# A change to a kernel

A Trainium2 kernel in Tile for eight cores. Each change is traced through the code before it is run; then its result is given, and at the end why.

## The inputs

From the reference program:

~~~python
D_MODEL = 1024
BATCH = 1
SEQ = 256
DEPTH = 2
GRID_W = 64
CTX_LEN = 256
NA_HEADS = 8
HEAD_DIM = 64
NA_WIDTH = NA_HEADS * HEAD_DIM
WIN_H_MAX = 8
WIN_W = 16
QBLK_W = 16
KBLK_W = QBLK_W + WIN_W
ROPE_THETA = 100.0
HY_WIDTH = 512
HY_ORDER = 2
HY_SHORT = 3
HY_BANDS = 16
HY_EMB = 1 + 2 * HY_BANDS
HY_FILTER_HIDDEN = 64
HY_SIN_FREQ = 1.0
HY_MAX_DECAY = math.log(1e-2) / 0.3
HY_MIN_DECAY = math.log(1e-2) / 1.5
N_BRANCH = 2
IN_COLS = 3 * NA_WIDTH + (HY_ORDER + 1) * HY_WIDTH + N_BRANCH * D_MODEL
N_GROUPS = 4
EXPERTS_PER_GROUP = 8
N_EXPERTS = N_GROUPS * EXPERTS_PER_GROUP
TOP_K = 2
D_EXPERT = 256
EPS = 1e-6
F32 = jnp.float32
kernel_name = 'hybrid_natten_hyena_hmoe_block'
_drawn_inputs = setup_float32
def setup_float32(seed: int = 0) -> dict:
    key = jax.random.key(0)
    ks = list(jax.random.split(key, 40))
    cnt = [0]
    def nrm(shape, scale):
        k = ks[cnt[0]]
        cnt[0] += 1
        return scale * jax.random.normal(k, shape, F32)
    D = D_MODEL
    G, E, F = N_GROUPS, EXPERTS_PER_GROUP, D_EXPERT
    return {
        'x': nrm((BATCH, SEQ, D), 1.0),
        'c': nrm((BATCH, D), 1.0),
        'ctx': nrm((BATCH, CTX_LEN, D), 1.0),
        'c_ctx': nrm((D,), 1.0),
        'ada_w': nrm((DEPTH, D, 6 * D), 0.5 * D ** -0.5),
        'ada_b': nrm((DEPTH, 6 * D), 0.02),
        'norm_mix': 1.0 + nrm((DEPTH, D), 0.05),
        'norm_ffn': 1.0 + nrm((DEPTH, D), 0.05),
        'w_in': nrm((DEPTH, D, IN_COLS), D ** -0.5),
        'q_norm': 1.0 + nrm((DEPTH, HEAD_DIM), 0.05),
        'k_norm': 1.0 + nrm((DEPTH, HEAD_DIM), 0.05),
        'rpb': nrm((DEPTH, NA_HEADS, 2 * WIN_H_MAX - 1, 2 * WIN_W - 1), 0.1),
        'short_w': nrm((DEPTH, HY_SHORT, (HY_ORDER + 1) * HY_WIDTH), 0.5),
        'short_b': nrm((DEPTH, (HY_ORDER + 1) * HY_WIDTH), 0.02),
        'flt_w1': nrm((DEPTH, HY_EMB, HY_FILTER_HIDDEN), HY_EMB ** -0.5),
        'flt_b1': nrm((DEPTH, HY_FILTER_HIDDEN), 0.1),
        'flt_w2': nrm((DEPTH, HY_FILTER_HIDDEN, HY_FILTER_HIDDEN), HY_FILTER_HIDDEN ** -0.5),
        'flt_b2': nrm((DEPTH, HY_FILTER_HIDDEN), 0.1),
        'flt_w3': nrm((DEPTH, HY_FILTER_HIDDEN, 2 * HY_ORDER * HY_WIDTH), HY_FILTER_HIDDEN ** -0.5),
        'hy_skip': nrm((DEPTH, HY_ORDER, HY_WIDTH), 1.0),
        'w_br_a': nrm((DEPTH, NA_WIDTH, D), NA_WIDTH ** -0.5),
        'w_br_b': nrm((DEPTH, HY_WIDTH, D), HY_WIDTH ** -0.5),
        'w_out': nrm((DEPTH, D, D), D ** -0.5),
        'w_group': nrm((DEPTH, D, G), D ** -0.5),
        'b_group': nrm((DEPTH, G), 0.01),
        'w_router': nrm((DEPTH, D, G * E), D ** -0.5),
        'b_router': nrm((DEPTH, G * E), 0.01),
        'moe_w1': nrm((DEPTH, G, E, D, F), D ** -0.5),
        'moe_w3': nrm((DEPTH, G, E, D, F), D ** -0.5),
        'moe_w2': nrm((DEPTH, G, E, F, D), F ** -0.5),
    }
def setup_float32(seed=0):
    import zlib
    import numpy as np
    out = dict(_drawn_inputs(seed))
    spreads = {}
    factors = {'q_norm': 8.0,
     'k_norm': 8.0,
     'rpb': 23.03,
     'short_b': 6.476,
     'flt_b1': 5.444,
     'flt_b2': 4.581,
     'b_group': 7.448,
     'b_router': 5.667}
    for name, (base, spread) in spreads.items():
        noise = np.random.default_rng([zlib.crc32(name.encode()), seed]).standard_normal(out[name].shape)
        drawn = base * np.exp(spread * noise) if base else spread * noise
        out[name] = jnp.asarray(drawn.astype(out[name].dtype))
    for name, factor in factors.items():
        out[name] = (out[name] * factor).astype(out[name].dtype)
    return out
def setup_inputs():
    return {k: jnp.asarray(v).astype(jnp.bfloat16) for k, v in setup_float32(0).items()}
~~~

## The kernel

This version passes the check below. Parts that the changes do not touch are left out, as marked.

~~~python
import math
import numpy as np
import ml_dtypes
import concourse.bass as bass
from concourse import mybir
from concourse.kernels.custom_comms.mesh import tile_mesh_allgather_device, tile_mesh_alltoall_device
BF = mybir.dt.bfloat16
HF = mybir.dt.float16
F32 = mybir.dt.float32
U32 = mybir.dt.uint32
ACT = mybir.ActivationFunctionType
ALU = mybir.AluOpType
AX = mybir.AxisListType
G = [list(range(8))]
EPS = 1e-6
CORES = ("core_a", "core_b", "hbm")
def input_shard_spec():
    return {
        "ada_w": (None, None, CORES),
        "ada_b": (None, CORES),
        "rpb": (None, CORES, None, None),
        "moe_w1": (None, None, CORES, None, None),
        "moe_w3": (None, None, CORES, None, None),
        "moe_w2": (None, None, CORES, None, None),
    }
def _consts():
    bf = ml_dtypes.bfloat16
    c = {}
    t = np.arange(256)
    w = 2 * np.pi * (t + 0.5) / 512.0
    ang = np.outer(t, w)
    C, S = np.cos(ang), np.sin(ang)
# ... lines 33 to 37 left out
    tt = pos / 255.0
    ww = 2 * np.pi * pos / 256.0
    f = np.linspace(1e-4, 15, 16)
    z = np.concatenate([tt[:, None], np.cos(f[None] * ww[:, None]), -np.sin(f[None] * ww[:, None])], -1)
    c["zT"] = np.ascontiguousarray(z.T).astype(np.float32)
    dmin, dmax = math.log(1e-2) / 1.5, math.log(1e-2) / 0.3
    deltas = np.abs(np.linspace(dmin, dmax, 512))
    dec = np.exp(-tt[:, None] * deltas[None])
# ... lines 46 to 62 left out
    m = np.tile(m[::-1], (2, 4))
# ... lines 64 to 77 left out
def kernel(tc, ins, outs):
    nc = tc.nc
    out = outs[0]
    V, A, PE, GP, SP = nc.vector, nc.scalar, nc.tensor, nc.gpsimd, nc.sync
    C = {k: nc.inline_tensor(v, name="c_" + k) for k, v in _consts().items()}
# ... lines 83 to 90 left out
    def ps(shape, dt=F32):
        return psp.tile(shape, dt, name="ps", tag="ps")
    def ct(shape, dt, name):
        return const.tile(shape, dt, name=name)
    def load_const(name, shape, dt, eng):
        t = ct(shape, dt, "k_" + name)
        eng.dma_start(out=t[:], in_=C[name][:])
        return t
    def gate(dst, src):
        GP.tensor_copy(dst, src)
    W = {}
    def warm(x, n):
        w = min(512, x.shape[1])
        p = ps([128, w])
        for _ in range(n):
            PE.matmul(p[:], x[:, 0:128], x[:, 0:w], start=True, stop=True)
    ENG = mybir.EngineType
# ... lines 108 to 110 left out
    def load_ada(l, after=None):
        t = wp.tile([128, 8, 768], BF, name="ada%d" % l, tag="wo")
        if after is not None:
            gate(t[0:1, 0, 0:1], after)
        for q in range(2):
            SP.dma_start(out=t[:, q * 4:(q + 1) * 4, :], in_=ins["ada_w"][l, q * 512:(q + 1) * 512, :].rearrange("(k p) c -> p k c", p=128))
        W["ada", l] = t
    def win_piece(l, g):
        src = ins["w_in"][l].rearrange("(k p) c -> p k c", p=128)
        t = W["win", l]
        if g < 6:
            SP.dma_start(out=t[:, :, g * 64:(g + 1) * 64], in_=src[:, :, bass.ds(pid * 64 + g * 512, 64)])
        else:
            g -= 6
            SP.dma_start(out=t[:, :, 384 + g * 128:512 + g * 128], in_=src[:, :, bass.ds(pid * 128 + 3072 + g * 1024, 128)])
    def alloc_win(l):
        W["win", l] = wp.tile([128, 8, 640], BF, name="win%d" % l, tag="win")
    def rsqrt_act(dst, mean):
        A.activation(dst, mean, ACT.Ln, bias=eps[:])
        A.activation(dst, dst, ACT.Exp, scale=-0.5)
    def ln_exp_tables():
        tc.keep_in_program_order(A.preload_act_table_set("natural_log_exp_and_others"))
    def rsqrt(dst, mean):
        V.tensor_scalar(dst, mean, EPS, None, ALU.add)
        GP.tensor_tensor(dst, dst, mhalf[:, 0:dst.shape[1]], ALU.pow)
    eps = ct([128, 1], F32, "eps")
    V.memset(eps[:], EPS)
    mhalf = ct([128, 4], F32, "mhalf")
    V.memset(mhalf[:], -0.5)
    rowsA = ct([32, 128], BF, "rowsA")
    rowsB = ct([64, 128], BF, "rowsB")
    V.memset(rowsB[:], 0.0)
    onesb = ct([128, 128], BF, "onesb")
    V.memset(onesb[:], 1.0)
    iota1h = ct([128, 64], HF, "iota1h")
    onesf = ct([128, 128], F32, "onesf")
    V.memset(onesf[:], 1.0)
    SP.dma_start(out=rowsA[0:8, :], in_=ins["c"][0].rearrange("(k p) -> k p", p=128))
    A.dma_start(out=rowsA[8:16, :], in_=ins["c_ctx"].rearrange("(k p) -> k p", p=128))
    identb = load_const("identb", [128, 128], BF, A)
    A.dma_start(out=rowsA[16:28, :], in_=ins["ada_b"].rearrange("l (j p) -> (l j) p", p=128))
    identh = load_const("identh", [128, 128], HF, A)
    xt = []
    for s, nm in enumerate(("x", "ctx")):
        t = big.tile([128, 2, 1024], BF, name="xt%d" % s, tag=("yp0", "cwb")[s])
        SP.dma_start(out=t[:], in_=ins[nm][0].rearrange("(i p) d -> p i d", p=128))
        xt.append(t)
    load_ada(0)
    zT = load_const("zT", [33, 256], F32, GP)
    fw1 = ct([33, 2, 64], BF, "fw1b")
    GP.dma_start(out=fw1[:], in_=ins["flt_w1"].rearrange("l k c -> k l c"))
    fb = ct([64, 2, 2], BF, "fb")
    for j in range(2):
        GP.dma_start(out=fb[:, j, :], in_=ins["flt_b%d" % (j + 1)].rearrange("l p -> p l"), allow_slow_non_contiguous=True)
    fw2 = ct([64, 2, 64], BF, "fw2b")
    GP.dma_start(out=fw2[:], in_=ins["flt_w2"].rearrange("l k c -> k l c"))
    GP.dma_start(out=rowsB[0:16, :], in_=ins["norm_mix"].rearrange("l (k p) -> (l k) p", p=128))
    GP.dma_start(out=rowsB[16:32, :], in_=ins["norm_ffn"].rearrange("l (k p) -> (l k) p", p=128))
    swr = ins["short_w"].rearrange("l k c -> (l k) c")
    for row, c0, off in ((32, 0, 0), (32, 64, 512), (38, 64, 1024)):
        SP.dma_start(out=rowsB[row:row + 6, c0:c0 + 64], in_=swr[:, bass.ds(pid * 64 + off, 64)])
    for row, c0, off in ((44, 0, 0), (44, 64, 512), (46, 64, 1024)):
        SP.dma_start(out=rowsB[row:row + 2, c0:c0 + 64], in_=ins["short_b"][:, bass.ds(pid * 64 + off, 64)])
    alloc_win(0)
    for g in range(3):
        win_piece(0, g)
    wr = ct([128, 2, 8, 40], BF, "wr")
    br = ct([1, 2, 40], BF, "br")
    V.memset(wr[:, :, :, 4:8], 0.0)
    V.memset(br[:, :, 4:8], -1e30)
    ss0 = ct([128, 4], F32, "ss0")
    xh = big.tile([128, 8, 2, 256], HF, name="xh", tag="ev")
    fw1f = ct([33, 2, 64], F32, "fw1f")
    fbf = ct([64, 2, 2], F32, "fbf")
    fw2f = ct([64, 2, 64], F32, "fw2f")
    FH = ct([64, 2, 256], F32, "FH")
    TB = ct([128, 48], F32, "TB")
    MA, MOD = {}, {}
    def x_square(n):
        sq = wk.tile([128, 1024], BF, name="sq0", tag="sq0", bufs=2)
        A.activation(sq[:], xt[n // 2][:, n % 2, :], ACT.Square, scale=1.0 / 32, accum_out=ss0[:, n:n + 1])
    def x_scale(n):
        xn = wk.tile([128, 1024], HF, name="xn0", tag="xn0", bufs=2)
        V.tensor_scalar(xn[:], xt[n // 2][:, n % 2, :], ss0[:, n:n + 1], None, ALU.mult)
        return xn
    def x_turn(n, xn):
        pt = ps([128, 8, 128], HF)
        for k in range(8):
            PE.transpose(pt[:, k, :], xn[:, k * 128:(k + 1) * 128], identh[:])
        (V.tensor_copy if n % 2 == 0 else A.copy)(xh[:, :, n // 2, (n % 2) * 128:(n % 2 + 1) * 128], pt[:])
    def mod_mm(l, k0, k1):
        p = ps([128, 6, 2])
        for j in range(6):
            for k in range(k0, k1):
                PE.matmul(p[:, j], W["ada", l][:, k, j * 128:(j + 1) * 128], csil[:, :, k], start=(k == k0), stop=(k == k1 - 1))
        return p
    def mod_bias(l):
        return TA[:, 16 + 6 * l:22 + 6 * l].unsqueeze(2).to_broadcast([128, 6, 2])
    def mod_tiles(l):
        MA[l] = ct([128, 8, 12], F32, "moda%d" % l)
        return ct([128, 6, 2], F32, "modc%d" % l), MA[l]
    def mod_finish(l):
        m = MA[l][:].rearrange("p r (j s) -> p (r j) s", s=2)
        r = {}
        for w, (ish, isc, nm) in enumerate(((0, 1, "1"), (3, 4, "2"))):
            a = ct([128, 8, 2], F32, "A%s%d" % (nm, l))
            V.scalar_tensor_tensor(a[:], m[:, isc * 8:isc * 8 + 8, :], 1.0,
                                   TB[:, w * 16 + l * 8:w * 16 + l * 8 + 8].unsqueeze(2).to_broadcast([128, 8, 2]), ALU.add, ALU.mult)
            r["A" + nm] = a[:]
            r["B" + nm] = m[:, ish * 8:ish * 8 + 8, :]
            if l == 0 and w == 0:
                yield r
        g1 = ct([128, 8, 2], F32, "G1h%d" % l)
        V.tensor_scalar(g1[:], m[:, 16:24, :], 0.5, None, ALU.mult)
        r["G1"] = g1[:]
        r["G2"] = m[:, 40:48, :]
        MOD[l] = r
        yield r
    MG = 12582912.0
    def filter_mm(j, rhs):
        p = ps([64, 2, 256])
        for l in range(2):
            PE.matmul(p[:, l], (fw1f, fw2f)[j][:, l, :], rhs(l), start=True, stop=True)
        x = wk.tile([64, 2, 256], F32, name="fx", tag="u1")
        for l in range(2):
            V.tensor_scalar(x[:, l], p[:, l], fbf[:, j, l:l + 1], None, ALU.add)
        return x
    def filter_red1(x, eng):
        km = big.tile([64, 2, 256], F32, name="fk", tag="nxa")
        eng.tensor_scalar(km[:], x[:], 1.0 / (2 * math.pi), MG, ALU.mult, ALU.add)
        return km
    def filter_red2(x, km, eng):
        eng.tensor_scalar(km[:], km[:], MG, -2 * math.pi, ALU.subtract, ALU.mult)
        eng.tensor_tensor(x[:], x[:], km[:], ALU.add)
        eng.tensor_scalar(x[:], x[:], 3.1415925, -3.1415925, ALU.min, ALU.max)
    e0 = ExitStack()
    mc0, ma0 = mod_tiles(0)
    cc0 = e0.enter_context(tc.collective(replica_groups=G, shared_outs=[ma0[:]], sems=1))
    pA = ps([128, 32], BF)
    PE.transpose(pA[:, 0:28], rowsA[0:28, :], identb[0:28, 0:28])
    TA = ct([128, 28], F32, "TA")
    V.tensor_copy(TA[:], pA[:, 0:28])
    x_square(0)
    th = ct([128, 16], F32, "cth")
    A.activation(th[:], TA[:, 0:16], ACT.Tanh, scale=0.5)
    V.tensor_scalar(th[:], th[:], 1.0, 0.5, ALU.add, ALU.mult)
    csil = ct([128, 2, 8], BF, "csil")
    V.tensor_tensor(csil[:].rearrange("p s k -> p (s k)"), th[:], TA[:, 0:16], ALU.mult)
    V.tensor_copy(fw1f[:], fw1[:])
    for n in range(1, 4):
        x_square(n)
    rsqrt(ss0[:, 0:2], ss0[:, 0:2])
    xn0, xn1 = x_scale(0), x_scale(1)
    V.tensor_copy(fbf[:], fb[:])
    fx = filter_mm(0, lambda l: zT[:])
    rsqrt(ss0[:, 2:4], ss0[:, 2:4])
    km = filter_red1(fx, GP)
    p = mod_mm(0, 0, 4)
    V.tensor_tensor(mc0[:], p[:], mod_bias(0), ALU.add)
    x_turn(0, xn0)
    xn2 = x_scale(2)
    p = mod_mm(0, 4, 8)
    V.tensor_tensor(mc0[:], p[:], mc0[:], ALU.add)
    inc = cc0.remote_dma_broadcast_einops(ma0[:], mc0[:].rearrange("p j s -> p (j s)"), remote_sem=cc0.sems[0], repeat="R p f -> S p R f")
    cc0.wait_inc(cc0.sems[0], inc, acquire=[ma0[:]])
    e0.close()
    fw3 = ct([64, 2, 4, 64], BF, "fw3b")
    gate(fw3[0:1, 0, 0, 0:1], mc0[0:1, 0, 0:1])
    filter_red2(fx, km, GP)
    x_turn(1, xn1)
    xn3 = x_scale(3)
    pB = ps([128, 64], BF)
    PE.transpose(pB[:, 0:48], rowsB[0:48, :], identb[0:48, 0:48])
    V.tensor_copy(TB[:], pB[:, 0:48])
    x_turn(2, xn2)
    x_turn(3, xn3)
    V.tensor_copy(fw2f[:], fw2[:])
    mf0 = mod_finish(0)
    m0 = next(mf0)
    h0 = big.tile([128, 8, 2, 256], HF, name="h0", tag="h0")
    for s in range(2):
        for k in range(8):
            a, b = m0["A1"][:, k, s:s + 1], m0["B1"][:, k, s:s + 1]
            if k in ((1, 4, 6), (2, 5))[s]:
                A.activation(h0[:, k, s, :], xh[:, k, s, :], ACT.Identity, scale=a, bias=b)
            else:
                V.tensor_scalar(h0[:, k, s, :], xh[:, k, s, :], a, b, ALU.mult, ALU.add)
    def qkv_mm(pq, pv, win, hl, s):
        for i in range(2):
            for k in range(8):
                PE.matmul(pq[:, s, i, :], hl(k, s, i), win[:, k, 0:128], start=(k == 0), stop=(k == 7))
            for k in range(8):
                PE.matmul(pv[:, s, i, :], hl(k, s, i), win[:, k, 128:192], start=(k == 0), stop=(k == 7))
    def hl0(k, s, i):
        return h0[:, k, s, i * 128:(i + 1) * 128]
    A.activation(FH[:], fx[:], ACT.Sin)
    pqv = ps([128, 2, 2, 128]), ps([128, 2, 2, 64])
    qkv_mm(*pqv, W["win", 0], hl0, 0)
    fx = filter_mm(1, lambda l: FH[:, l, :])
    filter_red2(fx, filter_red1(fx, V), V)
    A.activation(FH[:], fx[:], ACT.Sin)
    A.preload_act_table_set("natural_log_exp_and_others")
    qkv_mm(*pqv, W["win", 0], hl0, 1)
    pro.close()
    next(mf0)
    for l in range(2):
        SP.dma_start(out=fw3[:, l], in_=ins["flt_w3"][l].rearrange("k (a c) -> k a c", a=4)[:, :, bass.ds(pid * 64, 64)])
    decay = ct([128, 2, 2, 64], F32, "decay")
    SP.dma_start(out=decay[:], in_=C["decay"][:, :, :, bass.ds(pid * 64, 64)])
    dftf = load_const("dftf", [128, 2, 2, 256], BF, SP)
    for g in range(3, 6):
        win_piece(0, g)
    fpack = load_const("fpack", [128, 228], F32, SP)
    identf, iota4, iotae, iota1 = fpack[:, 0:128], fpack[:, 128:132], fpack[:, 132:164], fpack[:, 164:228]
    rope = load_const("rope", [128, 2, 2, 2, 64], F32, SP)
    gnb = ct([128, 2, 2, 64], BF, "gnb")
    SP.dma_start(out=gnb[:, :, 0, :], in_=ins["q_norm"][:, :].partition_broadcast(128))
    SP.dma_start(out=gnb[:, :, 1, :], in_=ins["k_norm"][:, :].partition_broadcast(128))
    gnf = ct([128, 2, 2, 64], F32, "gnf")
    V.tensor_scalar(gnf[:, :, 0, :], gnb[:, :, 0, :], 0.125, None, ALU.mult)
    V.tensor_copy(gnf[:, :, 1, :], gnb[:, :, 1, :])
    V.tensor_copy(iota1h[:], iota1)
    bpack = load_const("bpack", [128, 1792], BF, SP)
    tri = bpack[:, 1664:1792]
    dfti = bpack[:, 0:1024].rearrange("p (a i f) -> p a i f", a=2, i=2)
    flip = bpack[:, 1024:1152]
    mask = bpack[:, 1152:1664].rearrange("p (i c) -> p i c", i=2)
    skip = ct([128, 2, 2, 64], BF, "skip")
    SP.dma_start(out=skip[:].rearrange("p l o c -> p (l o) c"),
                 in_=ins["hy_skip"].rearrange("l o c -> (l o) c")[:, bass.ds(pid * 64, 64)].partition_broadcast(128))
    for g in range(6, 8):
        win_piece(0, g)
    def load_bias(l):
        bias = ct([128, 2, 256], BF, "bias%d" % l)
        rp = ins["rpb"]
        for qr in range(4):
            i, h = qr // 2, qr % 2
            base = rp[l, 0, 0, 0:1]
            src = bass.AP(base.tensor, base.offset + (7 - qr) * 31 + 15 - 63, [[1, 64], [31, 4], [1, 64]])
            SP.dma_start(out=bias[h * 64:(h + 1) * 64, i, :].rearrange("p (r c) -> p r c", r=4), in_=src)
        V.tensor_tensor(bias[:], bias[:], mask, ALU.min)
        W["bias", l] = bias
    load_bias(0)
    xo = big.tile([64, 1024], BF, name="xo", tag="yr1")
    SP.dma_start(out=xo[0:32, :], in_=ins["x"][0, bass.ds(pid * 32, 32), :])
    SP.dma_start(out=xo[32:64, :], in_=ins["ctx"][0, bass.ds(pid * 32, 32), :])
    def load_wab(l):
        wab = wp.tile([128, 8, 1024], BF, name="wab%d" % l, tag="wab")
        SP.dma_start(out=wab[0:64], in_=ins["w_br_a"][l].rearrange("(r p) d -> p r d", p=64))
        SP.dma_start(out=wab[64:128], in_=ins["w_br_b"][l].rearrange("(r p) d -> p r d", p=64))
        W["wab", l] = wab
    def load_wo(l, after=None):
        wo = wp.tile([128, 8, 1024], BF, name="wo%d" % l, tag="wo")
        for q in range(2):
            if after is not None and q == 0:
                gate(wo[0:1, 0, 0:1], after)
            SP.dma_start(out=wo[:, q * 4:(q + 1) * 4, :], in_=ins["w_out"][l, q * 512:(q + 1) * 512, :].rearrange("(k p) d -> p k d", p=128))
        W["wo", l] = wo
    def load_w13(l, e, after=None):
        for nm in ("w1", "w3"):
            w = wp.tile([128, 8, 256], BF, name="%s_%d_%d" % (nm, l, e), tag=nm, bufs=4)
            if after is not None and nm == "w1":
                gate(w[0:1, 0, 0:1], after)
            SP.dma_start(out=w[:], in_=ins["moe_" + nm][l, e, 0].rearrange("(k p) f -> p k f", p=128))
            W[nm, l, e] = w
    def load_w2(l, e, after=None):
        w2 = wp.tile([128, 2, 1024], BF, name="w2_%d_%d" % (l, e), tag="w2", bufs=4)
        if after is not None:
            gate(w2[0:1, 0, 0:1], after)
        SP.dma_start(out=w2[:], in_=ins["moe_w2"][l, e, 0].rearrange("(k p) d -> p k d", p=128))
        W["w2", l, e] = w2
# ... lines 382 to 390 left out
    FK = {}
    def filter_rest(l):
        w3 = ct([64, 256], F32, "fw3%d" % l)
        V.tensor_copy(w3[:], fw3[:, l].rearrange("p a c -> p (a c)"))
        h2 = FH[:, l]
        p3 = ps([128, 2, 2, 128])
        for i in range(2):
            PE.matmul(p3[:, i], h2[:, i * 128:(i + 1) * 128], w3[:], start=True, stop=True)
        hh = wk.tile([128, 2, 2, 2, 64], F32, name="fhh", tag="u1")
        for o in range(2):
            V.tensor_tensor(hh[:, :, :, o, :], p3[:].rearrange("p l d (o c) -> p l d o c", o=2)[:, :, :, o, :], decay[:], ALU.mult)
        ab = big.tile([128, 2, 2, 128], F32, name="fab", tag="nxa")
# ... lines 403 to 406 left out
        inv = big.tile([128, 128], F32, name="finv", tag="finv")
        V.tensor_scalar(inv[:], pn[:], EPS, None, ALU.add)
        V.reciprocal(inv[:], inv[:])
        SD = big.tile([128, 2, 2, 128], BF, name="fsd", tag="nsq")
        h4 = hh[:].rearrange("p l d o c -> p l d (o c)")
        GP.tensor_tensor(SD[:, 0], h4[:, :, 0], h4[:, :, 1], ALU.add)
        V.tensor_tensor(SD[:, 1], h4[:, :, 0], h4[:, :, 1], ALU.subtract)
        K = ct([128, 2, 2, 2, 64], F32, "K%d" % l)
        Kv = K[:].rearrange("p a j o c -> p a j (o c)")
# ... lines 416 to 420 left out
        V.tensor_tensor(K[:].rearrange("p a j o c -> p (a j) (o c)"), pk[:].rearrange("p a j c -> p (a j) c"),
                        inv[:].unsqueeze(1).to_broadcast([128, 4, 128]), ALU.mult)
        GP.tensor_tensor(Kv[:, 0], Kv[:, 0], skip[:, l].rearrange("p o c -> p (o c)").unsqueeze(1).to_broadcast([128, 2, 128]), ALU.add)
        FK[l] = K
    xres = big.tile([128, 8, 2, 32], F32, name="xres")
    ard = big.tile([128, 8, 2, 64], BF, name="ard")
    GP.memset(ard[:], 0.0)
    hev = None
    for l in range(2):
        last = l == 1
        ns = 1 if last else 2
        T = 32 * ns
        N = 8 * T
        win = W["win", l]
        if l == 0:
            hl = hl0
            def hr(k):
                return h0[:, k, :, :]
        else:
            hc = big.tile([128, 8, 2, 8, 32], HF, name="hc", tag="h0")
            for k in range(8):
                (V.tensor_copy if k % 2 == 0 else A.copy)(hc[:, k], hev[:, :, k].rearrange("p r s t -> p s r t"))
            def hl(k, s, i):
                return hc[:, k, s, 4 * i:4 * i + 4, :].rearrange("p r t -> p (r t)")
            def hr(k):
                return hev[:, :, k, 0, :]
        ah = big.tile([128, 8, ns, 32], BF, name="ah%d" % l, tag="ah")
        gs = big.tile([128, 8, 2, ns, 32], BF, name="gs%d" % l, tag="gs")
        gr = big.tile([128, 8, 2, ns * 32], BF, name="gr%d" % l, tag="gr")
        HV = {}
        def hyena_proj():
            scf = TB[:, 32:48]
            pu = ps([128, ns, 256])
            for k in range(8):
                PE.matmul(pu[:].rearrange("p s t -> p (s t)"), win[:, k, 192:320], hr(k), start=(k == 0), stop=(k == 7))
            pu2 = ps([128, ns, 256])
            for k in range(8):
                PE.matmul(pu2[64:128].rearrange("p s t -> p (s t)"), win[:, k, 320:384], hr(k), start=(k == 0), stop=(k == 7))
            u1 = big.tile([128, ns, 256], F32, name="u1_%d" % l, tag="u1")
            u1b = big.tile([64, ns, 256], BF, name="u1b_%d" % l, tag="u1b")
            u2 = big.tile([128, ns, 256], F32, name="u2_%d" % l, tag="u2")
            for (dst, src, sl, lo) in ((u1, pu, 0, 0), (u2, pu2, 1, 64)):
                tap = lambda i: TB[lo:, 32 + sl * 6 + l * 3 + i:33 + sl * 6 + l * 3 + i]
                A.activation(dst[lo:], src[lo:], ACT.Identity, scale=tap(1), bias=TB[lo:, 44 + sl * 2 + l:45 + sl * 2 + l])
                V.scalar_tensor_tensor(dst[lo:, :, 1:256], src[lo:, :, 0:255], tap(0), dst[lo:, :, 1:256], ALU.mult, ALU.add)
                V.scalar_tensor_tensor(dst[lo:, :, 0:255], src[lo:, :, 1:256], tap(2), dst[lo:, :, 0:255], ALU.mult, ALU.add)
                if sl == 0:
                    A.copy(u1b[:], u1[0:64])
            HV["u"] = (u1, u1b, u2)
        def hyena():
            u1, u1b, u2 = HV["u"]
            K = FK[l]
            z, zlo = u1b, 0
            for o in range(2):
# ... lines 475 to 478 left out
                zt = wk.tile([128, 2, ns, 64], BF, name="zt", tag="zt")
                A.copy(zt[:], pz[:])
                yield
                pf = ps([128, 2, 2, ns, 64])
# ... lines 483 to 488 left out
                prod = wk.tile([128, 2, 2, 2, ns, 64], BF, name="prod", tag="prod")
# ... lines 490 to 493 left out
                XW = wk.tile([128, 2, 2, ns, 64], BF, name="XW", tag="XW")
                V.tensor_tensor(XW[:, 0], prod[:, 0, :, 0], prod[:, 1, :, 1], ALU.subtract)
                V.tensor_tensor(XW[:, 1], prod[:, 1, :, 0], prod[:, 0, :, 1], ALU.add)
                yield
                pc = ps([128, ns, 256])
# ... lines 499 to 505 left out
                if o == 0:
                    z1 = wk.tile([128, ns, 256], BF, name="z1", tag="z1")
                    V.tensor_tensor(z1[64:128], pc[64:128], u1[64:128], ALU.mult)
                    z, zlo = z1, 64
                else:
                    for s in range(ns):
                        V.tensor_tensor(ah[64:128, :, s, :], pc[64:128, s, :].rearrange("p (a t) -> p a t", t=32),
                                        u2[64:128, s, :].rearrange("p (a t) -> p a t", t=32), ALU.mult)
                yield
        AT = {}
        def qkv():
            pq = ps([128, 2, 2, 128])
            pv = ps([128, 2, 2, 64])
            for s in range(2):
                qkv_mm(pq, pv, win, hl, s)
            AT["p"] = (pq, pv)
        def attn_norm():
            pq, pv = AT["p"]
            pf = pq[:].rearrange("p s i (a d) -> p (s i a) d", a=2)
            sq = wk.tile([128, 8, 64], F32, name="sqk", tag="sq0", bufs=2)
            A.activation(sq[:], pf, ACT.Square, scale=0.125)
            v = big.tile([128, 2, 2, 64], BF, name="v%d" % l, tag="v")
            A.copy(v[:], pv[:])
            ss = wk.tile([128, 8], F32, name="ssk", tag="ssk")
            V.tensor_reduce(ss[:], sq[:], AX.X, ALU.add)
            rs = wk.tile([128, 8], F32, name="rsk", tag="rsk")
            rsqrt_act(rs[:], ss[:])
            yield
            qn = wk.tile([128, 8, 64], F32, name="qn", tag="xn0", bufs=2)
# ... lines 535 to 537 left out
            q0 = wk.tile([128, 2, 2, 64], F32, name="q0", tag="q0")
            V.tensor_tensor(q0[:].rearrange("p i a d -> p i (a d)"), qnv[:, 0], gn, ALU.mult)
            q1 = wk.tile([128, 2, 2, 64], HF, name="q1", tag="q1")
            GP.tensor_tensor(q1[:].rearrange("p i a d -> p i (a d)"), qnv[:, 1], gn, ALU.mult)
            yield
            r1 = wk.tile([128, 2, 2, 64], F32, name="r1", tag="r1")
            r2 = wk.tile([128, 2, 2, 64], F32, name="r2", tag="r2")
            rot = wk.tile([128, 2, 2, 64], HF, name="rot", tag="rot")
            pl = wk.tile([128, 2, 64], HF, name="qpl", tag="qpl")
            A.copy(pl[:], q0[:, :, 0, :])
            GP.tensor_tensor(r1[:], q0[:], rope[:, 0], ALU.mult)
            h5 = lambda t: t.rearrange("p i a (h b j) -> p (i a h) b j", h=2, b=2)
            for b in range(2):
                V.tensor_tensor(h5(r2[:])[:, :, b, :], h5(q0[:])[:, :, 1 - b, :], h5(rope[:, 1])[:, :, b, :], ALU.mult)
            V.tensor_tensor(rot[:], r1[:], r2[:], ALU.add)
            yield
            pT = ps([64, 4, 128], HF)
# ... lines 555 to 558 left out
            t1 = wk.tile([64, 4, 128], HF, name="qkT1", tag="qkT1")
            A.copy(t1[:, 2 * last:4, :], pT[:, 2 * last:4, :])
            pT = ps([64, 6, 128], HF)
            for i in range(2):
# ... lines 563 to 566 left out
            t0 = wk.tile([64, 6, 128], HF, name="qkT0", tag="qkT0")
# ... lines 568 to 570 left out
        def attn_soft():
# ... lines 572 to 575 left out
            for s in range(ns):
                nk = 4 if s == 0 else 2
                Pm = wk.tile([128, 2, 128 * nk], HF, name="Pm%d" % s, tag=("sq0", "Pm1")[s], bufs=(2, 1)[s])
                for i in range(2):
                    S = ps([128, 128 * nk])
                    if s == 0:
                        PE.matmul(S[:, 0:256], flip, bias[:, i, :], start=True, stop=False)
                        PE.matmul(S[:, 0:256], t0[:, i, :], kx, start=False, stop=True)
                        PE.matmul(S[:, 256:512], t0[:, 4 + i, :], kc, start=True, stop=True)
                    else:
                        PE.matmul(S[:], t1[:, i, :], kc, start=True, stop=True)
                    mx = wk.tile([128, 1], F32, name="mx", tag="mx", bufs=4)
                    V.tensor_reduce(mx[:], S[:], AX.X, ALU.max, negate=True)
                    sm = wk.tile([128, 1], F32, name="sm", tag="sm", bufs=4)
                    A.activation(Pm[:, i, :], S[:], ACT.Exp, bias=mx[:], accum_out=sm[:])
# ... lines 591 to 598 left out
                PT = wk.tile([128, nk, 2, 128], HF, name="PT%d" % s, tag=("xn0", "PT1")[s], bufs=(2, 1)[s])
                V.tensor_copy(PT[:, 0:nk // 2], pT[:, 0:nk // 2])
                A.copy(PT[:, nk // 2:], pT[:, nk // 2:])
                yield
                po = ps([64, 256])
                for k in range(nk):
                    vt = v[:, k // 2, k % 2, :] if s == 0 else v[:, 1, k, :]
                    PE.matmul(po[:], vt, PT[:, k].rearrange("p i t -> p (i t)"), start=(k == 0), stop=(k == nk - 1))
                A.copy(ah[0:64, :, s, :], po[:].rearrange("p (a t) -> p a t", t=32))
                yield
        def gates(lead):
            for _ in range(lead):
                yield
            for g in range(2):
                p = ps([128, ns, 8, 32])
                for k in range(8):
                    if k == 4:
                        yield
                    PE.matmul(p[:].rearrange("p s a t -> p (s a t)"), win[:, k, 384 + g * 128:512 + g * 128], hr(k), start=(k == 0), stop=(k == 7))
                A.activation(gs[:, :, g], p[:].rearrange("p s a t -> p a s t"), ACT.Tanh, scale=0.5)
                yield
            tile_mesh_alltoall_device(tc, gr[:].rearrange("p r g t -> p r (g t)"), gs[:].rearrange("p r g s t -> p r (g s t)"), replica_groups=G)
        def weave(*gens):
            gens = list(gens)
            while gens:
                for g in list(gens):
                    try:
                        next(g)
                    except StopIteration:
                        gens.remove(g)
        def chain(*gens):
            for g in gens:
                yield from g()
        if l == 0:
# ... lines 633 to 635 left out
            weave(chain(attn_norm, attn_soft), hyena(), gates(4))
            pt = ps([128, 8, 64], BF)
            for k in range(8):
                PE.transpose(pt[:, k, :], xo[:, k * 128:(k + 1) * 128], identb[0:64, 0:64])
            V.tensor_copy(xres[:].rearrange("p k s t -> p k (s t)"), pt[:])
        else:
            hyena_proj()
            qkv()
            weave(hyena(), chain(attn_norm, attn_soft), gates(2))
        warm(W["wab", l][:].rearrange("p r d -> p (r d)"), 5)
        ar = big.tile([128, 8, T], BF, name="ar%d" % l, tag="ar")
# ... lines 647 to 652 left out
        V.tensor_copy(ard[0:64, :, 0, 0:T], ar[0:64])
        A.copy(ard[64:128, :, 1, 0:T], ar[64:128])
        ln_exp_tables()
        wab, wo = W["wab", l], W["wo", l]
        y = big.tile([128, 8, T], BF, name="y%d" % l, tag="y")
        for hf in range(2):
# ... lines 659 to 662 left out
            for d2 in range(2):
                dd = slice(hf * 4 + d2 * 2, hf * 4 + d2 * 2 + 2)
                yab = wk.tile([128, 2, 2, T], BF, name="yab", tag="yab", bufs=2)
                V.scalar_tensor_tensor(yab[:], gr[:, dd].rearrange("p r g t -> p r g t"), 1.0, pab[d2][:], ALU.add, ALU.mult)
                V.tensor_tensor(y[:, dd], yab[:, :, 0], yab[:, :, 1], ALU.add)
        po = ps([128, 8, T])
        for d in range(8):
# ... lines 670 to 673 left out
        else:
            xr = big.tile([128, 8, 1, 32], F32, name="xr1")
            GP.tensor_copy(xr[:], xres[:, :, 0:1, :])
        def bc(ap, k0=0, k1=8, st=ns):
            return ap[:, k0:k1, 0:st].rearrange("p k s -> p (k s)").unsqueeze(2).to_broadcast([128, (k1 - k0) * st, 32]) if st == 2 \
                else ap[:, k0:k1, 0:1].to_broadcast([128, k1 - k0, 32])
        def fl(ap):
            return ap.rearrange("p k s t -> p (k s) t")
        def resid(p, g, k0=0, k1=8):
            tmp = wk.tile([128, (k1 - k0) * ns, 32], F32, name="rtmp", tag="u1", bufs=1)
            V.tensor_tensor(tmp[:], p.rearrange("p k (s t) -> p (k s) t", t=32), bc(g, k0, k1), ALU.mult)
            V.tensor_tensor(fl(xr[:, k0:k1]), fl(xr[:, k0:k1]), tmp[:], ALU.add)
        def norm(a, b, dst, nst):
            sq = big.tile([128, 8, nst * 32], BF, name="nsq", tag="nsq")
# ... lines 688 to 691 left out
            xa = big.tile([128, 8 * nst, 32], F32, name="nxa", tag="nxa")
            V.tensor_tensor(xa[:], fl(xr[:]), bc(a, 0, 8, nst), ALU.mult)
            rs = wk.tile([128, nst * 32], F32, name="nms", tag="nms")
            rsqrt_act(rs[:], pn[:])
            V.tensor_tensor(xa[:].rearrange("p (k s) t -> p k (s t)", s=nst), xa[:].rearrange("p (k s) t -> p k (s t)", s=nst),
                            rs[:].unsqueeze(1).to_broadcast([128, 8, nst * 32]), ALU.mult)
            V.tensor_tensor(fl(dst[:]), xa[:], bc(b, 0, 8, nst), ALU.add)
        resid(po[:], MOD[l]["G1"])
        h2 = big.tile([128, 8, ns, 32], HF, name="h2_%d" % l, tag="h2")
        norm(MOD[l]["A2"], MOD[l]["B2"], h2, ns)
        J = T // 16
        pt = ps([T, 8, 128], HF)
        for k in range(8):
            PE.transpose(pt[:, k, :], h2[:, k].rearrange("p s t -> p (s t)"), identh[:])
        hto = wk.tile([T, 8, 128], HF, name="hto%d" % l, tag="sq0", bufs=2)
        V.tensor_copy(hto[:, 0:5], pt[:, 0:5])
        A.copy(hto[:, 5:8], pt[:, 5:8])
        htok = big.tile([128, J, 1024], HF, name="htok%d" % l, tag="ev")
        cwt = big.tile([128, J, 4], HF, name="cwt%d" % l, tag="cwt")
# ... lines 711 to 719 left out
        def rt(shape, dt, nm):
            return wk.tile(shape, dt, name="r_" + nm, tag="r_" + nm, bufs=1)
        m8, i8 = rt([T, 8], F32, "m8"), rt([T, 8], U32, "i8")
        V.max(m8[:], pl_[:, 0:8])
        V.max_index(i8[:], m8[:], pl_[:, 0:8])
        gi = rt([T, 1], F32, "gi")
# ... lines 726 to 729 left out
        V.tensor_tensor(el[:].rearrange("p (g e) -> p g e", g=4), pl_[:, 8:40].rearrange("p (g e) -> p g e", g=4),
                        pen[:].unsqueeze(2).to_broadcast([T, 4, 8]), ALU.subtract)
        v8, j8 = rt([T, 8], F32, "v8"), rt([T, 8], U32, "j8")
        V.max(v8[:], el[:])
        V.max_index(j8[:], v8[:], el[:])
        jf = rt([T, 2], F32, "jf")
# ... lines 736 to 749 left out
        V.tensor_scalar(c2[:], iotae[0:T], jf[:, 1:2], w12[:, 1:2], ALU.is_equal, ALU.mult)
        V.tensor_tensor(cw[:], c1[:], c2[:], ALU.add)
        inc.append(cc.remote_dma_broadcast_einops(cwt[:], cw[:].rearrange("t (s g) -> t s g", g=4), remote_sem=cc.sems[1],
                                                  rearrange="R (j p) S g -> S (R p) j g", sizes={"j": J}))
# ... lines 754 to 756 left out
        if l == 0:
            mc1, ma1 = mod_tiles(1)
            p = mod_mm(1, 0, 8)
            tc.keep_in_program_order(V.tensor_tensor(mc1[:], p[:], mod_bias(1), ALU.add))
            tile_mesh_allgather_device(tc, ma1[:], mc1[:].rearrange("p j s -> p (j s)"), "R p f -> S p R f", replica_groups=G)
        if l == 0:
            alloc_win(1)
            gate(W["win", 1][0:1, 0, 0:1], cwt[0:1, 0, 0:1])
            for g in range(8):
                win_piece(1, g)
            load_wab(1)
            load_bias(1)
        mt = big.tile([128, J, 4], BF, name="mt%d" % l, tag="mt")
# ... lines 770 to 777 left out
        cnt = rt([1, 1], mybir.dt.int32, "cnt")
        V.tensor_reduce(cnt[:], pp[0:1, J, :], AX.X, ALU.max)
        pos = rt([128, J, 4], HF, "pos%d" % l)
        V.scalar_tensor_tensor(pos[:], pp[:, 0:J], 1.0, mt[:], ALU.add, ALU.mult)
        warm(htok[:].rearrange("p j d -> p (j d)"), 3)
        O = big.tile([128, J, 4, 64], HF, name="onehot%d" % l, tag="onehot")
# ... lines 784 to 787 left out
        yps = [big.tile([128, 8, d1 - d0, T], BF, name="yp%d_%d" % (l, i), tag="yp%d" % i) for i, (d0, d1) in enumerate(grp)]
        mh = big.tile([128, 4096], BF, name="mh%d" % l, tag="h0")
        mo = big.tile([128, 2048], HF, name="mo%d" % l, tag="cwb")
        def y_out(d, p):
            (V.tensor_copy if d % 2 == 0 else A.copy)(yps[d // 3][:, :, d % 3, :], p)
        def silu_mul(dst, p1, p3, shape, extra=None):
            sa = wk.tile(shape, BF, name="sa", tag="XW")
            A.activation(sa[:], p1, ACT.Tanh, scale=0.5)
            sb = wk.tile(shape, BF, name="sb", tag="z1")
            V.scalar_tensor_tensor(sb[:], sa[:], 1.0, p1, ALU.add, ALU.mult)
            if extra is not None:
                V.tensor_tensor(sb[:], sb[:], extra, ALU.mult)
            V.tensor_tensor(dst, p3, sb[:] if len(dst.shape) == 2 else sb[:].rearrange("p (r t) -> p r t", t=dst.shape[2]), ALU.mult)
        rv = nc.values_load(cnt[0:1, 0:1], engines={ENG.PE, ENG.DVE, ENG.Activation}, min_val=0, max_val=512)
        with tc.If(rv > 64, preferred_fallthrough_block=False) as cmp:
# ... lines 803 to 806 left out
            for j in range(J):
                pt = ps([128, 8, 128], HF)
                for k in range(8):
                    PE.transpose(pt[:, k, :], htok[:, j, k * 128:(k + 1) * 128], identh[:])
                V.tensor_copy(evj, pt[:])
                V.tensor_copy(ctj, cwt[:, j].unsqueeze(2).to_broadcast([128, 4, 128]))
                pc = ps([128, 4, 128])
                for e in range(4):
                    PE.matmul(pc[:, e], ctj[:, e], identh[:], start=True, stop=True)
                A.copy(cwj, pc[:])
                for e in range(4):
                    for f in range(2):
# ... lines 819 to 824 left out
            for d in range(8):
                p = ps([128, 8, T])
                n = 0
                for e in range(4):
                    for f in range(2):
                        PE.matmul(p[:].rearrange("p r t -> p (r t)"), W["w2", l, e][:, f, d * 128:(d + 1) * 128],
                                  hid[:, e, f, :, 0:J, :] if J == 4 else hid[:, e, f, :, 0:J, :].rearrange("p r j t -> p r (j t)"),
                                  start=(n == 0), stop=(n == 7))
                        n += 1
# ... lines 834 to 836 left out
        with cmp.Else():
# ... lines 838 to 841 left out
            for d2 in range(4):
                pg = ps([128, 2, 256])
                for dd in range(2):
                    d = d2 * 2 + dd
                    for j in range(J):
                        PE.matmul(pg[:, dd], htok[:, j, d * 128:(d + 1) * 128], O[:, j].rearrange("p e s -> p (e s)"), start=(j == 0), stop=(j == J - 1))
                (V.tensor_copy if d2 % 2 == 0 else A.copy)(hs[:, d2 * 2:d2 * 2 + 2], pg[:])
            for q in range(2):
                p1, p3 = ps([128, 4, 64]), ps([128, 4, 64])
# ... lines 851 to 856 left out
            for q in range(2):
                pS = ps([128, J, 128], HF)
                for j in range(J):
                    PE.transpose(pS[:, j], O[:, j, 2 * q:2 * q + 2].rearrange("p e s -> p (e s)"), identh[:])
                (V.tensor_copy if q == 0 else A.copy)(sc[:, q].rearrange("c (r j p) -> c j r p", r=8, j=J), pS[:].rearrange("c j (r p) -> c j r p", r=8))
            pc = ps([128, 8])
            for q in range(2):
# ... lines 864 to 868 left out
            for q in range(2):
                for hf in range(2):
# ... lines 871 to 876 left out
                    if hf == 0:
                        V.tensor_scalar(dst, py[:], cws[:, q:q + 1], None, ALU.mult)
                    else:
                        A.activation(dst, py[:], ACT.Copy, scale=cws[:, q:q + 1])
            for d in range(8):
# ... lines 882 to 887 left out
        yrs = [big.tile([128, 8, d1 - d0, T], BF, name="yr%d_%d" % (l, i), tag="yr%d" % i) for i, (d0, d1) in enumerate(grp)]
        fp = lambda t: t[:].rearrange("p r d t -> p r (d t)")
        with tc.collective(replica_groups=G, shared_outs=[fp(t) for t in yrs], sems=3) as cc:
            inc = [cc.remote_dma_broadcast_einops(fp(yr), fp(yp), remote_sem=sem, rearrange="R P S F -> S P R F")
# ... lines 892 to 905 left out
        if not last:
            h1 = big.tile([128, 8, 2, 32], HF, name="h1n", tag="h2")
            norm(MOD[1]["A1"], MOD[1]["B1"], h1, 2)
            hev = big.tile([128, 8, 8, 2, 32], HF, name="hev", tag="ev")
# ... lines 910 to 914 left out
            for e in range(1, 4):
                load_w13(1, e, g1 if e == 1 else None)
            for e in range(4):
                load_w2(1, e)
        else:
            of = big.tile([32, 1024], BF, name="of", tag="yp1")
            for hf in range(2):
                p = ps([32, 4, 128])
                for d in range(4):
                    PE.transpose(p[:, d, :], xr[:, hf * 4 + d, 0, :], identf)
                (V.tensor_copy if hf == 0 else A.copy)(of[:, hf * 512:(hf + 1) * 512], p[:].rearrange("p d c -> p (d c)"))
            oa = wp.tile([32, 8, 1024], BF, name="oa", tag="wab")
            tile_mesh_allgather_device(tc, oa[:], of[:], "R p f -> S p R f", replica_groups=G)
# ... lines 928 to 930 left out
~~~

## The check

Each version is built for the chip and then run in the instruction-level simulator with its race detector on. The run must end, and the outputs must be finite and agree with the reference within bounds. A version can fail by a data race, a semaphore race, a deadlock, NaN or inf, wrong values, a read of memory that it has not written, or a refusal by the build. The simulator fills memory that was never written with NaN and refuses most reads of bytes that still belong to an earlier tile. Tile gives a tile its slot at its first write; tiles of one tag take their slots in the order in which the code first writes them, while other ready work may be reordered; a deadlock over slots is found when the kernel is built. The race detector takes semaphore waits and drains, with what follows from them, as order. Queue order serves between TensorE's matmuls and transposes, except in the row-tile case below; on another engine it does not order a compute instruction's write after an earlier compute instruction's read, whatever the distance. It also counts as data races, when nothing orders them, two engines on one PSUM bank and 32-partition quadrant, reads included; two matmuls from different row tiles of one tiling mode into one bank and quadrant; and two Pool instructions in which different Q7 cores both read or both write the same 16 partitions, the cores being counted from each operand's start partition. A wait on an engine's compute instruction covers its earlier compute instructions. Most reads of SBUF or PSUM bytes last written under another tensor's name are refused, padding included.

## Change 1, to the kernel above

~~~diff
--- before.py
+++ after.py
@@ -172,7 +172,7 @@
     for row, c0, off in ((44, 0, 0), (44, 64, 512), (46, 64, 1024)):
         SP.dma_start(out=rowsB[row:row + 2, c0:c0 + 64], in_=ins["short_b"][:, bass.ds(pid * 64 + off, 64)])
     alloc_win(0)
-    for g in range(3):
+    for g in range(2):
         win_piece(0, g)
     wr = ct([128, 2, 8, 40], BF, "wr")
     br = ct([1, 2, 40], BF, "br")
@@ -197,7 +197,7 @@
         pt = ps([128, 8, 128], HF)
         for k in range(8):
             PE.transpose(pt[:, k, :], xn[:, k * 128:(k + 1) * 128], identh[:])
-        (V.tensor_copy if n % 2 == 0 else A.copy)(xh[:, :, n // 2, (n % 2) * 128:(n % 2 + 1) * 128], pt[:])
+        (A.copy if n == 1 else V.tensor_copy)(xh[:, :, n // 2, (n % 2) * 128:(n % 2 + 1) * 128], pt[:])
     def mod_mm(l, k0, k1):
         p = ps([128, 6, 2])
         for j in range(6):
@@ -275,14 +275,18 @@
     cc0.wait_inc(cc0.sems[0], inc, acquire=[ma0[:]])
     e0.close()
     fw3 = ct([64, 2, 4, 64], BF, "fw3b")
-    gate(fw3[0:1, 0, 0, 0:1], mc0[0:1, 0, 0:1])
-    filter_red2(fx, km, GP)
+    gate(W["win", 0][0:1, 0, 128:129], mc0[0:1, 0, 0:1])
+    win_piece(0, 2)
+    V.tensor_scalar(km[:], km[:], MG, -2 * math.pi, ALU.subtract, ALU.mult)
     x_turn(1, xn1)
     xn3 = x_scale(3)
     pB = ps([128, 64], BF)
     PE.transpose(pB[:, 0:48], rowsB[0:48, :], identb[0:48, 0:48])
     V.tensor_copy(TB[:], pB[:, 0:48])
+    V.tensor_tensor(fx[:], fx[:], km[:], ALU.add)
     x_turn(2, xn2)
+    V.tensor_scalar(fx[:], fx[:], 3.1415925, -3.1415925, ALU.min, ALU.max)
+    A.activation(FH[:], fx[:], ACT.Sin)
     x_turn(3, xn3)
     V.tensor_copy(fw2f[:], fw2[:])
     mf0 = mod_finish(0)
@@ -299,14 +303,14 @@
         for i in range(2):
             for k in range(8):
                 PE.matmul(pq[:, s, i, :], hl(k, s, i), win[:, k, 0:128], start=(k == 0), stop=(k == 7))
+        for i in range(2):
             for k in range(8):
                 PE.matmul(pv[:, s, i, :], hl(k, s, i), win[:, k, 128:192], start=(k == 0), stop=(k == 7))
     def hl0(k, s, i):
         return h0[:, k, s, i * 128:(i + 1) * 128]
-    A.activation(FH[:], fx[:], ACT.Sin)
     pqv = ps([128, 2, 2, 128]), ps([128, 2, 2, 64])
+    fx = filter_mm(1, lambda l: FH[:, l, :])
     qkv_mm(*pqv, W["win", 0], hl0, 0)
-    fx = filter_mm(1, lambda l: FH[:, l, :])
     filter_red2(fx, filter_red1(fx, V), V)
     A.activation(FH[:], fx[:], ACT.Sin)
     A.preload_act_table_set("natural_log_exp_and_others")
~~~

### Trace

1. Hunks in order.
 a. `for g in range(2)`: `win_piece(0, 2)` leaves the early load; it wrote columns 128:192 of `W["win", 0]`.
 b. `x_turn`: n=1 is evacuated by ScalarE, n=0, 2, 3 by VectorE; one `ps` bank each, destination `xh`.
 c. The gate moves from `fw3` to element [0, 0, 128] of win0, then `win_piece(0, 2)`. `filter_red2(fx, km, GP)` becomes three VectorE instructions spread among the turns; the first `Sin` into `FH` moves before `x_turn(3, xn3)`.
 d. `qkv_mm`: both pq groups of an s precede both pv groups. `filter_mm(1, ...)` precedes `qkv_mm(..., 0)`, which reorders first writes in tag `ps`.

2. Does every column of win0 still get written before it is read? Pieces 0 and 1 write 0:64 and 64:128. Piece 2 writes `g * 64:(g + 1) * 64` = 128:192 and is now issued after the gate. Pieces 3..5 write 192:384, and 6, 7 write 384:640. The first reader of 128:192 is `win[:, k, 128:192]` in `qkv_mm`, later in the code than piece 2, so Tile gives the matmul a wait on that DMA. No column is lost.

3. Is the gate legal, and ordered with the DMA? `GP.tensor_copy(dst, src)` takes win0[0:1, 0, 128:129] in BF and mc0[0:1, 0, 0:1] in F32: both SBUF, both [1, 1], both on partition 0. Byte offset 256 is a multiple of 2. `mc0` was last written by `V.tensor_tensor(mc0[:], p[:], mc0[:], ALU.add)`; the broadcast only reads it. The piece-2 DMA overwrites the gate's element, a write after a write on one tile that Tile orders with a semaphore. The element lies outside 0:128, where pieces 0 and 1 may still be landing. The stray mc0 value is overwritten before any matmul reads it.

4. Can SP block in a cycle? SP's piece 2 waits for the gate, the gate for mc0, and mc0 for `mod_mm(0, 4, 8)`, which needs ada0 and csil. Those loads were issued earlier on SP or ACT. Nothing on the way to mc0 reads win0 or any later SP load, so the chain ends.

5. fw3 without its gate: is it fully written? The loop `for l in range(2): SP.dma_start(out=fw3[:, l], ...)` covers both halves on all 64 partitions, before `filter_rest` reads them. The gate only delayed these loads.

6. Are the three VectorE instructions the same arithmetic? `filter_red2` did subtract MG and multiply by -2π on km, add into x, then clamp by min 3.1415925 and max -3.1415925. The new lines have the same operands, constants and order; `filter_red1(fx, GP)` still produces km on Pool, and the cross-engine read is a dependency through km. In-place chains fx → fx and km → km on one engine still need waits, since the Trainium skill's VectorE page says the pipeline flush does not make a same-engine read-after-write safe; Tile emits them from the tile accesses. Both operands start at partition 0, so the two-quadrant hang has no subject.

7. First Sin: fx is complete after the clamp, which precedes it in code. The second fx (tag `u1`) is first written in `filter_mm(1)`, after the p that depends on FH, hence after the Sin read the first fx. The second km (tag `nxa`) comes after the add that last read the first km. Neither slot forms a cycle, even with one buffer.

8. Is fw2f ready for `filter_mm(1)`? `V.tensor_copy(fw2f[:], fw2[:])` stands after `x_turn(3, xn3)`, still before the call. The second Sin overwrites FH after matmuls read it; that write after a read is tracked.

9. Activation tables: Sin now precedes Identity work in the h0 loop. The Trainium skill says cheap functions sit in every set and that a load is put before each activation that needs one. `preload_act_table_set` still follows the second Sin.

10. PSUM groups: pq is 2·2·128·4 = 2048 bytes, one bank; pv 1024 bytes, padded to its own. For s=0: pq i=0 with k=0..7 closes, pq i=1 closes, then pv i=0, pv i=1; s=1 the same. Each start clears bits of a bank where no group is open, and finished columns keep their data. filter_mm's p is [64, 2, 256] F32, 2048 bytes, another tile. It is now first written before pq, and slots follow first writes; its reader does not depend on pq, so it is freed.

11. x_turn engines: xh slices for n are disjoint 128-column pieces; each pt is read whole by one engine after eight transposes. Both engines may read PSUM and write HF to SBUF.

12. No tile grows. The riskiest new access is the gate inside the live win0 tile, closed by piece 2's own write over 128:192 ahead of `qkv_mm`. The forecast is a pass, with residual doubt over builder scheduling.

Verdict before the run: it passes the check (chance of passing: 92 in 100).

### Result

The version passed the check.

## Why change 1 passed

A near version read memory that it had not written, or went out of bounds:

~~~text
concourse.bass_interp.WorkerFailure: Worker process crashed during simulation: 1 (exit code 1), 2 (exit code 1), 3 (exit code 1), 4 (exit code 1), 5 (exit code 1), 6 (exit code 1), 7 (exit code 1), 8 (exit code 1)
Worker 1 raised RuntimeError: Attempt to read data for sbuf tensor win0_158 (id: 22) accessed memory that's partially uninitialized
(The other workers' errors are in this exception's `raised`, and on stderr.)
~~~

From that version to this one:

~~~diff
--- before.py
+++ after.py
@@ -277,4 +277,5 @@
     fw3 = ct([64, 2, 4, 64], BF, "fw3b")
     gate(W["win", 0][0:1, 0, 128:129], mc0[0:1, 0, 0:1])
+    win_piece(0, 2)
     V.tensor_scalar(km[:], km[:], MG, -2 * math.pi, ALU.subtract, ALU.mult)
     x_turn(1, xn1)
@@ -317,5 +318,4 @@
     pro.close()
     next(mf0)
-    win_piece(0, 2)
     for l in range(2):
         SP.dma_start(out=fw3[:, l], in_=ins["flt_w3"][l].rearrange("k (a c) -> k a c", a=4)[:, :, bass.ds(pid * 64, 64)])
~~~

The change takes `win_piece(0, 2)` out of the early loop, and with it the only writer of columns 128:192 of `W["win", 0]`, apart from one element. `qkv_mm` reads those columns through `win[:, k, 128:192]` in its pv matmuls. Tile orders a read after the writes that the code has already traced, so the DMA must stand in the code ahead of `qkv_mm(*pqv, W["win", 0], hl0, 0)`. The line `win_piece(0, 2)` directly after the gate does that; the matmuls then wait for it.

In the near version the call stood after `next(mf0)`, behind both `qkv_mm` calls. At the first pv matmul only `gate(W["win", 0][0:1, 0, 128:129], mc0[0:1, 0, 0:1])` had written there: one element on partition 0. The message says tensor `win0_158` was "partially uninitialized", which fits; it names no instruction, so the pv matmul is the likely reader. In the earlier kernel `for g in range(3)` had loaded the piece before any use.

The gate is harmless here because piece 2 overwrites its element, and that write is ordered after the gate. The rule that decides the case comes from the check's statement and the message: most reads of bytes never written are refused. The order in which Tile sees writer and reader comes from the code.

On a chip. No chip run of this version is shown, and a pass in the simulator leaves that open.

The trace in hindsight. The forecast was right. Step 2 decided it: it listed the column ranges of all the pieces and found piece 2 issued ahead of the first pv read, which is the very point where the near version failed. Step 3 closed the stray `mc0` element with piece 2's later write. Step 10's counts hold: pq 2048 bytes, pv 1024, filter_mm's p 2048. Step 9 rested on the builder placing table loads, and step 10 on slot behaviour; the pass settles the latter for the build and the simulator, as it does the residual doubt over scheduling in step 12. Step 8 and the matmul group order are also borne out by the correct values.

To carry over. When a load is moved later in a Tile kernel, check that its call still stands in the code before the first read of those columns; a one-element gate write does not stand in for the load.
